# A change to a kernel

A Trainium2 kernel in Tile for eight cores. Each change is traced through the code before it is run; then its result is given, and at the end why.

## The inputs

From the reference program:

~~~python
D_MODEL = 1024
BATCH = 1
SEQ = 1024
DEPTH = 1
D_CONV = 512
CONV_K = 3
N_HEADS = 8
HEAD_DIM = 64
D_ATTN = N_HEADS * HEAD_DIM
N_IDX_HEADS = 8
IDX_DIM = 64
TOPK_MAX = 256
Q_BLOCK = 128
N_BUCKETS = 32
MAX_EXACT = 16
MAX_DISTANCE = 128
D_FF = -(-8 * D_MODEL // (3 * 256)) * 256
EPS = 1e-6
PROJ_SIZES = (
    D_CONV, D_CONV, D_CONV,
    D_ATTN, HEAD_DIM, HEAD_DIM,
    N_IDX_HEADS * IDX_DIM, IDX_DIM,
    N_IDX_HEADS,
    D_MODEL, D_MODEL,
)
N_PROJ = int(sum(PROJ_SIZES))
PROJ_SPLITS = [int(v) for v in np.cumsum(PROJ_SIZES)[:-1]]
DEPTH_2 = 2
N_A = DEPTH_2 // 2
N_B = DEPTH_2 - N_A
EXPAND = 2
A_WIDTH = EXPAND * D_MODEL
POOL_WINDOWS = (2, 4, 8, 16)
N_POOL_GROUPS = len(POOL_WINDOWS)
GROUP_WIDTH = A_WIDTH // N_POOL_GROUPS
N_HEADS_2 = D_MODEL // HEAD_DIM
N_KV_HEADS = max(1, N_HEADS_2 // 8)
GQA_GROUPS = N_HEADS_2 // N_KV_HEADS
B_WIDTH = N_HEADS_2 * HEAD_DIM
WINDOW = 128
BLOCK = 128
NEG_INF = -1e30
_drawn_inputs = setup_float32
def setup_float32(seed=0):
    out = dict(first_inputs(seed))
    for name, value in second_inputs(seed + 1).items():
        if name != "x":
            out[name + "_2"] = value
    return out
def setup_float32(seed=0):
    import zlib
    import numpy as np
    out = dict(_drawn_inputs(seed))
    spreads = {}
    factors = {'b_gate': 8.0,
     'g_ffn': 4.18,
     'g_final': 2.687,
     'norm_g_2': 4.14,
     'ada_b_2': 3.817,
     'a_scale_2': 3.036,
     'kv_norm_g_2': 8.0,
     'kv_ada_b_2': 8.0,
     'b_sinks_2': 37.023,
     'rel_bias_2': 3.197}
    for name, (base, spread) in spreads.items():
        noise = np.random.default_rng([zlib.crc32(name.encode()), seed]).standard_normal(out[name].shape)
        drawn = base * np.exp(spread * noise) if base else spread * noise
        out[name] = __import__('jax').numpy.asarray(drawn.astype(out[name].dtype))
    for name, factor in factors.items():
        out[name] = (out[name] * factor).astype(out[name].dtype)
    return out
def setup_inputs():
    return {k: jnp.asarray(v).astype(jnp.bfloat16) for k, v in setup_float32(0).items()}
~~~

## The kernel

This version passes the check below. Parts that the changes do not touch are left out, as marked.

~~~python
import math
import numpy as np
import ml_dtypes
import concourse.bass as bass
from concourse import mybir
from concourse.replica_groups import get_cc_xor_peer_info
BF = mybir.dt.bfloat16
F32 = mybir.dt.float32
H16 = mybir.dt.float16
AF = mybir.ActivationFunctionType
ALU = mybir.AluOpType
AX = mybir.AxisListType
P = 128
NEG = -1e30
ALL = ("core_a", "core_b", "hbm")
GROUPS = [list(range(8))]
def input_shard_spec():
    return {
        "x": (None, ALL, None),
        "ada_w_2": (None, None, ALL),
        "ada_b_2": (None, ALL),
        "kv_ada_w_2": (None, ALL),
        "kv_ada_b_2": (ALL,),
        "w_ffn_gate": (None, None, "hbm"),
        "w_ffn_up": (None, None, "hbm"),
        "w_ffn_down": (None, "hbm", None),
    }
def _bucket(n):
    n = np.maximum(n, 0)
    large = 16 + (np.log(np.maximum(n, 1).astype(np.float32) / np.float32(16))
                  / np.float32(math.log(8)) * np.float32(16)).astype(np.int32)
    return np.where(n < 16, n, np.minimum(large, 31)).astype(np.int64)
C_CM, C_FLAG, C_W = 0, 1024, 1036
C_BAND, C_BANDH = 0, 512
# ... lines 35 to 84 left out
N_BIS = 12
RING = 9
def kernel(tc, ins, outs):
# ... lines 88 to 95 left out
    with ExitStack() as es:
# ... lines 97 to 100 left out
        dp = es.enter_context(tc.tile_pool(name="dp", bufs=1, space=bass.MemoryType.DRAM))
        uid = [0]
        KO = (0, 5, 1, 6, 2, 7, 3, 4)
        def nm(s):
            uid[0] += 1
            return f"{s}_{uid[0]}"
        cur = [sb]
        def S(shape, dt=BF, name="t", tag=None, bufs=None):
            return cur[0].tile(shape, dt, name=nm(name), tag=tag or nm(name), bufs=bufs)
        def G(shape, dt=BF, name="t"):
            return sb.tile(shape, dt, name=nm(name), tag=nm(name))
        def T(shape, dt=BF, tag="t", bufs=None):
            return tmp.tile(shape, dt, name=nm(tag), tag=tag, bufs=bufs)
        def PS(shape, dt=F32):
            return ps.tile(shape, dt, name=nm("ps"), tag="ps")
        def PS2(shape=(P, 1024), dt=F32):
            return ps2.tile(list(shape), dt, name=nm("ps2"), tag="ps2")
        DEP = mybir.DependencyInfo(mybir.DependencyClass.Sync, mybir.DependencyReason.DATA)
        NOSYNC = mybir.DependencyInfo(mybir.DependencyClass.NoSync, mybir.DependencyReason.DATA)
        issued = []
        hold = []
        def wdma(out, in_):
            d = nc.sync.dma_start(out=out, in_=in_)
            if len(issued) >= 2:
                tc.add_manual_dep(d.ins, issued[-2].ins.name, DEP, reason="two loads in flight")
            while hold:
                tc.add_manual_dep(d.ins, getattr(hold[-1], 'ins', hold.pop()).name, DEP, reason="exchange first")
            issued.append(d)
        def W8(src2d, c0, n=512, k0=0, nk=8):
            t = wp.tile([P, nk, n], BF, name=nm("w"), tag="w")
            wdma(t[:], src2d.rearrange("(k p) f -> p k f", p=P)[:, k0:k0 + nk, c0:c0 + n])
            return t
        def W4(src2d, k0, nk=4):
            t = wp.tile([P, nk, 1024], BF, name=nm("w"), tag="w")
            wdma(t[:], src2d.rearrange("(k p) f -> p k f", p=P)[:, k0:k0 + nk, :])
            return t
        mm = nc.tensor.matmul
        V = nc.vector
# ... lines 139 to 149 left out
        V.memset(wz16[:], 0.0)
        def keep_warm(n):
            t = PS([P, 512])
            for _ in range(n):
                mm(t[:], lhsT=wz16[:, 0:P], rhs=wz16[:], start=True, stop=True)
# ... lines 155 to 157 left out
        w_kv1 = wp.tile([P, 8, 200], BF, name=nm("w"), tag="w")
# ... lines 159 to 163 left out
        ident, flip = st[:, 0:P], st[:, P:2 * P]
# ... lines 165 to 191 left out
        VT = G([P, 92], F32, "VT")
        def vec(name, k, n=1):
            return VT[:, off[name] + k:off[name] + k + n]
# ... lines 195 to 198 left out
        def newton(v):
            r = S([P, 1], F32, "rstd")
            w = S([P, 1], F32, "rw")
            it = S([P, 1], mybir.dt.int32, "ri")
            V.tensor_scalar(it[:], v.bitcast(mybir.dt.int32), 1, None, ALU.logical_shift_right)
            V.tensor_scalar(r[:].bitcast(mybir.dt.int32), it[:], -1.0, 1597463007.0, ALU.mult, ALU.add)
            for c in (3.0, 12.0):
                V.scalar_tensor_tensor(w[:], r[:], v, r[:], ALU.mult, ALU.mult)
                V.scalar_tensor_tensor(r[:], w[:], -c, r[:], ALU.add, ALU.mult)
            return r
        def sumsq(aps, accs):
            for a, c in zip(aps, accs):
                j = T([P, a.shape[-1]], BF, "junk")
                nc.scalar.activation(j[:], a, AF.Square, scale=0.5, accum_out=c)
        def rstd_halves(aps):
            ss = S([P, 2], F32, "ss")
            sumsq(aps, [ss[:, 0:1], ss[:, 1:2]])
            return rstd_of(ss)
        def rstd_of(ss):
            v = S([P, 1], F32, "rv")
            V.tensor_scalar(v[:], ss[:, 0:1], ss[:, 1:2], 256e-6, ALU.add, ALU.add)
            return newton(v[:])
        def pre(ss):
            v = S([P, 1], F32, "rv")
            V.tensor_scalar(v[:], ss[:, 0:1], ss[:, 1:2], 256e-6, ALU.add, ALU.add)
            return v
        def post_sum(v, last):
            v2 = S([P, 1], F32, "rv2")
            V.tensor_tensor(v2[:], v[:], last, ALU.add)
            return v2[:]
        def halves(t):
            return [t[:, 0:512], t[:, 512:1024]]
        def cast16(src):
            xn = T([P, 1024], H16, "xn")
            for a, b in zip(halves(xn), halves(src)):
                V.tensor_copy(a, b)
            return xn
        def scaleT(xn, r):
            dg = T([P, P], H16, "dg")
            V.tensor_scalar(dg[:], id16, r[:], None, ALU.mult)
            ta, tb, tc_ = PS([P, 4, P]), PS([P, 1, P]), PS([P, 3, P])
            for k in (0, 1, 2, 3, 5, 6, 7, 4):
                t = ta[:, k, :] if k < 4 else tb[:, 0, :] if k == 4 else tc_[:, k - 5, :]
                mm(t, lhsT=xn[:, k * P:(k + 1) * P], rhs=dg[:], start=True, stop=True)
            return ta, tb, tc_
        def transpose8(src_bf):
            tp = PS([P, 8, P], H16)
            for k in range(8):
                nc.tensor.transpose(tp[:, k, :], src_bf[:, k * P:(k + 1) * P], id16)
            return tp
        def gT(tp, name, out):
            ta, tb, tc_ = tp
            V.tensor_tensor(out[:, 0:4, :], ta[:], vec(name, 0, 4).unsqueeze(2).to_broadcast([P, 4, P]), ALU.mult)
            for k in range(5, 8):
                nc.scalar.activation(out[:, k, :], tc_[:, k - 5, :], AF.Copy, scale=vec(name, k))
            V.tensor_scalar(out[:, 4, :], tb[:, 0, :], vec(name, 4), None, ALU.mult)
        def modT(tp, A, B, out):
            ta, tb, tc_ = tp
            for k in range(4):
                V.tensor_scalar(out[:, k, :], ta[:, k, :], A[:, k:k + 1], B[:, k:k + 1], ALU.mult, ALU.add)
            for k in (5, 6, 7, 4):
                t = tb[:, 0, :] if k == 4 else tc_[:, k - 5, :]
                nc.scalar.activation(out[:, k, :], t, AF.Identity, bias=B[:, k:k + 1], scale=A[:, k:k + 1])
# ... lines 262 to 268 left out
        def dup(c):
            wd = T([P, 8, 2, 64], H16, "wd")
            V.tensor_copy(wd[:], w_kv1[:, :, c:c + 64].unsqueeze(2).to_broadcast([P, 8, 2, 64]))
            return wd
        def proj_dup(dst, wd):
            for k in KO:
                mm(dst, lhsT=wd[:, k, :, :].rearrange("p a b -> p (a b)"), rhs=hT[:, k, :], start=k == KO[0], stop=k == KO[-1])
        trig = [None]
        def gather(src, f, tag=None):
            ev = S([P, 8, f], H16, "ev", tag)
            with tc.collective(replica_groups=GROUPS, shared_outs=[ev[:]], sems=1) as cc:
                (recv,) = cc.sems
                cc.remote_dma_broadcast_einops(ev[:], src, remote_sem=recv, repeat="R p f -> S p R f")
                trig[0] = cc.last_trigger
                cc.wait_inc(recv, 16, acquire=[ev[:]])
            return ev
        def exchange(parts):
            with tc.collective(replica_groups=GROUPS, shared_outs=[d for d, _ in parts], sems=len(parts),
                               alternate_barrier_sems=True) as cc:
                for arm in tc.SwitchCoreId([mybir.EngineType.Pool], n=128):
                    pi = get_cc_xor_peer_info(arm.logical, 1, node_id_4=arm.node_id_4)
                    for sem, (d, s_) in zip(cc.sems, parts):
                        cc.remote_dma(d, s_, remote_sem=sem, pid=pi.peer_pid, routing_id=pi.peer_routing_id,
                                      dma_engine_mask=pi.peer_dma_mask)
                    n = pi.peer_dma_mask.bit_count()
                for sem, (d, _) in zip(cc.sems, parts):
                    cc.wait_inc(sem, n, acquire=[d])
# ... lines 296 to 315 left out
        def projT(dst, w, sc):
            pq = PS([P, 4, P])
            for i in range(4):
                for k in KO:
                    mm(pq[:, i, :], lhsT=w[:, k, i * P:(i + 1) * P], rhs=hT[:, k, :], start=k == KO[0], stop=k == KO[-1])
            for b in range(2):
                pr = slice(b * 64, b * 64 + 64)
                d = dst[pr].rearrange("p (a b) f -> p b a f", b=2)[:, b]
                if b or dst is qT:
                    nc.scalar.activation(d, pq[pr], AF.Copy, scale=sc)
                else:
                    V.tensor_scalar(d, pq[pr], sc, None, ALU.mult)
# ... lines 328 to 347 left out
        tc.add_manual_dep(d.ins, trig_ik.ins.name, DEP, reason="exchange first")
# ... lines 349 to 352 left out
        def s_qk(i):
            hf, h = i // 8, i % 8
            pr = slice((h % 2) * 64, (h % 2) * 64 + 64)
            dpb[i] = PS([P, 512])
            mm(dpb[i][:], lhsT=iqT[:, h, :], rhs=rot_ik[hf][:], start=True, stop=True)
        def s_relu(i):
            rl = rlb[i] = T([P, 512], H16, "rl", 4)
            if i and (i % 2 == 0 or i in (11, 13)):
                nc.scalar.activation(rl[:], dpb.pop(i)[:], AF.Relu)
            else:
                V.tensor_scalar(rl[:], dpb.pop(i)[:], 0.0, None, ALU.max)
        def s_sum(i):
            hf, h = i // 8, i % 8
            cs = slice(hf * 512, (hf + 1) * 512)
            mm(sc_ps[hf][:, cs], lhsT=diw[:, h, :], rhs=rlb.pop(i)[:], start=h == 0, stop=h == 7)
        def s_ext(hf):
            cs = slice(hf * 512, (hf + 1) * 512)
            V.tensor_tensor_reduce(s_sb[:, cs], sc_ps[hf][:, cs], cm[:, cs], 1.0, -3e38, ALU.add, ALU.max, ext[:, hf:hf + 1])
            V.tensor_reduce(ext[:, 2 + hf:3 + hf], sc_ps[hf][:, cs], AX.X, ALU.min)
# ... lines 372 to 397 left out
        r1p = PS([8, 384])
        mm(r1p[:], lhsT=rb1[:], rhs=st[0:32, 256:640], start=True, stop=True)
        r2p = PS([16, 384])
        mm(r2p[:], lhsT=rb2[:], rhs=st[0:33, 640:1024], start=True, stop=True)
        R1 = S([8, 384], H16, "R1")
        nc.scalar.activation(R1[:], r1p[:], AF.Copy)
        R2 = S([16, 384], BF, "R2")
        nc.scalar.activation(R2[:], r2p[:], AF.Copy)
        R1d = dp.tile([8, 384], H16, name="R1d", tag="R1d")
        R2d = dp.tile([16, 384], BF, name="R2d", tag="R2d")
# ... lines 408 to 413 left out
        lo = S([P, 1], F32, "lo")
        V.tensor_tensor(hi[:], ext[:, 0:1], ext[:, 1:2], ALU.max)
        V.tensor_tensor(lo[:], ext[:, 2:3], ext[:, 3:4], ALU.min)
        nrm = S([P, 1], F32, "nrm")
        V.tensor_scalar(nrm[:], hi[:], lo[:], 1e-30, ALU.subtract, ALU.max)
        V.reciprocal(nrm[:], nrm[:])
        nb = S([P, 1], F32, "nb")
        V.scalar_tensor_tensor(nb[:], lo[:], -1.0, nrm[:], ALU.mult, ALU.mult)
        s16 = S([P, 1024], H16, "s16")
        nc.scalar.activation(s16[:, 0:512], s_sb[:, 0:512], AF.Relu, bias=nb[:], scale=nrm[:])
        sc2 = T([P, 1024], F32, "ls")
        V.tensor_scalar(sc2[:, 0:512], s_sb[:, 512:1024], lo[:], lo[:], ALU.max, ALU.subtract)
        V.tensor_scalar(s16[:, 512:1024], sc2[:, 0:512], nrm[:], None, ALU.mult)
        sP = S([P, 1024], F32, "sP")
        nc.gpsimd.tensor_scalar(sP[:], s_sb[:], lo[:], -1.0, ALU.subtract, ALU.max)
        cjunk = S([P, 1024], BF, "cjunk")
        cnt = S([P, N_BIS], F32, "cnt")
# ... lines 431 to 435 left out
        for i in range(N_BIS):
            step = 2.0 ** -(i + 2)
            c = cnt[:, i:i + 1]
            V.tensor_scalar(cjunk[:], s16[:], mid[:], None, ALU.is_ge, ALU.add, accum_out=c)
            V.tensor_scalar(inc[:], c, 255.5, 2.0 * step, ALU.is_ge, ALU.mult)
            V.scalar_tensor_tensor(mid[:], inc[:], 0.0 if i == N_BIS - 1 else -step, mid[:], ALU.add, ALU.add)
        sm = S([P, 1024], F32, "sm", "sbuf0", 1)
        V.scalar_tensor_tensor(sm[:], s16[:], mid[:], sP[:], ALU.is_lt, ALU.mult)
        m8 = S([P, 8], F32, "m8")
        V.max(m8[:], sm[:])
        V.tensor_scalar(fail[:], cnt[:], 255.5, None, ALU.is_lt)
        V.tensor_tensor_reduce(fail[:], cnt[:], fail[:], 1.0, 248.0, ALU.mult, ALU.max, chi[:])
        j8 = S([P, 8], F32, "j8")
        thr = S([P, 1], F32, "thr")
        V.scalar_tensor_tensor(j8[:], flags[:, 4:12], chi[:], m8[:], ALU.is_equal, ALU.mult, accum_out=thr[:])
        V.tensor_scalar(thr[:], thr[:], flags[:, 1:2], flags[:, 2:3], ALU.mult, ALU.add)
        am = S([P, 1024], BF, "am")
# ... lines 453 to 455 left out
        for i in range(3):
            pc = PS([P, 4, P])
            for j in range(4):
                for k in KO:
                    mm(pc[:, j, :], lhsT=wc[i][:, k, j * P:(j + 1) * P], rhs=hT[:, k, :], start=k == KO[0], stop=k == KO[-1])
            pcv.append(pc)
            if i == 0:
                cb = S([P, 4, P], F32, "cb")
                nc.scalar.activation(cb[:], pc[:], AF.Copy)
            if i == 1:
                cc_sb = S([P, 4, P], F32, "cc_sb")
                nc.scalar.activation(cc_sb[:], pc[:], AF.Copy)
        uT = S([P, 4, P + 2], H16, "uT")
        cx_sb = T([P, 4, P], F32, "mb")
        nc.scalar.activation(cx_sb[:], pcv[2][:], AF.Copy)
        nc.gpsimd.tensor_tensor(uT[:, :, 2:P + 2], cc_sb[:], cx_sb[:], ALU.mult)
        uh = S([P, 4, 2], H16, "uh")
# ... lines 473 to 481 left out
        for q4 in range(4):
# ... lines 483 to 488 left out
            def gate_tanh(q4=q4, pg=pg):
                for j in range(4):
                    c = q4 * 4 + j
                    nc.scalar.activation(gth[:, c, :], pg[:, j, :], AF.Tanh, bias=hbg[:, c:c + 1], scale=0.5)
            if q4 < 3:
                gate_tanh()
# ... lines 495 to 500 left out
        ADA = ((ins["ada_w_2"][0], 0, 384), (ins["ada_w_2"][1], 384, 384), (ins["kv_ada_w_2"][:, :], 768, 256))
        def conv_out():
            yc = PS([P, 4, P])
            for j in range(4):
                for kk_ in range(3):
                    mm(yc[:, j, :], lhsT=dcw[:, kk_ * 4 + j, :], rhs=uT[:, j, kk_:kk_ + P], start=kk_ == 0, stop=kk_ == 2)
            yc_sb = T([P, 4, P], F32, "mb")
            nc.scalar.activation(yc_sb[:], yc[:], AF.Copy)
            nc.gpsimd.tensor_tensor(yaT[:], yc_sb[:], cb[:], ALU.mult)
        def branch_a(hf):
            pa = PS([P, 4, P])
            for j in range(4):
                for k in range(4):
                    mm(pa[:, j, :], lhsT=wba[:, k, (hf * 4 + j) * P:(hf * 4 + j + 1) * P], rhs=yaT[:, k, :],
                       start=k == 0, stop=k == 3)
            pa_sb = T([P, 4, P], F32, "sg")
            nc.scalar.activation(pa_sb[:], pa[:], AF.Copy)
            mA = mrgA[:, hf * 4:(hf + 1) * 4, :]
            nc.gpsimd.tensor_tensor(mA, gth[:, hf * 4:(hf + 1) * 4, :], pa_sb[:], ALU.mult)
            nc.gpsimd.tensor_tensor(mA, mA, pa_sb[:], ALU.add)
        def ada_out():
            ard = dp.tile([1, 1024], F32, name="ard", tag="ard")
            aal = dp.tile([8, 1024], F32, name="aal", tag="aal")
            nc.gpsimd.dma_start(out=ard[:], in_=arow[:])
            from concourse.kernels.custom_comms.mesh import tile_mesh_allgather_device
            tile_mesh_allgather_device(tc, aal[:], ard[:], replica_groups=GROUPS)
            return aal
# ... lines 528 to 535 left out
        def qk(h):
            pr = slice((h % 2) * 64, (h % 2) * 64 + 64)
            lg = lgs[h] = PS2()
            mm(lg[:, 0:512], lhsT=qT[:, h, :], rhs=rot_kv[:, 0:4, 0:P], start=True, stop=True)
            mm(lg[:, 512:1024], lhsT=qT[:, h, :], rhs=rot_kv[:, 4:8, 0:P], start=True, stop=False)
            mm(lg[:, 768:1024], lhsT=flip16, rhs=F1[:, h, :], start=False, stop=True)
        def soft(h):
            ls = T([P, 1024], F32, "ls")
            V.tensor_tensor_reduce(ls[:], lgs.pop(h)[:], am[:], -1.0, 3e38, ALU.add, ALU.min, nmx[:, h:h + 1])
            pe = pes[h] = T([P, 1024], H16, "pe")
            nc.scalar.activation(pe[:], ls[:], AF.Exp, bias=nmx[:, h:h + 1], scale=-1.0, accum_out=esum[:, h:h + 1])
        def turn(h):
            V.reciprocal(rs[:, h:h + 1], esum[:, h:h + 1])
            tp = transpose8(pes.pop(h))
            pT = pTs[h] = T([P, 8, P], H16, "pT")
            V.tensor_copy(pT[:], tp[:])
        def pv(h):
            pT = pTs.pop(h)
            for j in range(8):
                mm(o_ps[:, h, :], lhsT=pT[:, j, :], rhs=rot_kv[:, j, P:192], start=j == 0, stop=j == 7)
            nc.scalar.activation(at[:, h * 64:(h + 1) * 64], o_ps[:, h, :], AF.Copy, scale=rs[:, h:h + 1])
        def pair(k):
            atp = PS([P, P], H16)
            nc.tensor.transpose(atp[:], at[:, k * P:(k + 1) * P], id16)
            V.tensor_copy(atT[:, k, :], atp[:])
        def ada(u):
            i, k = u // 8, u % 8
            src, c0, n = ADA[i]
            if k == 0:
                was[i] = W8(src, 0, n)
                pas[i] = PS([1, n])
                mm(pas[i][:], lhsT=one[:], rhs=abr[:, c0:c0 + n], start=True, stop=False)
            mm(pas[i][:], lhsT=csT[:, k:k + 1], rhs=was[i][:, k, :], start=False, stop=k == 7)
            if k == 7:
                nc.scalar.activation(arow[:, c0:c0 + n], pas[i][:], AF.Copy)
        wbb, pbs = [], []
        HALVES = (slice(0, 512), slice(512, 1024))
        COLS = (slice(0, 512), slice(512, 768), slice(768, 1024))
        id2 = S([P, P], H16, "id2")
        nc.gpsimd.tensor_scalar(id2[:], id16, 2.0, None, ALU.mult)
        def wbb_part(ks, hf):
            if not wbb:
                wbb.append(W4(ins["w_branch_b"][0], 0))
            if len(pbs) == hf:
                pbs.append(PS2())
            for j in range(4):
                for k in ks:
                    mm(pbs[hf][:, j * P:(j + 1) * P], lhsT=wbb[0][:, k, (hf * 4 + j) * P:(hf * 4 + j + 1) * P],
                       rhs=atT[:, k, :], start=k == 0 and j == 0, stop=k == 3 and j == 3)
        with tc.manual_schedule(engines={mybir.EngineType.PE, mybir.EngineType.DVE, mybir.EngineType.Activation}):
# ... lines 586 to 596 left out
            for h in range(4):
# ... lines 598 to 601 left out
                if h < 2:
                    branch_a(h)
                else:
                    ada(u)
                    u += 1
# ... lines 607 to 628 left out
            po = [PS([P, c.stop - c.start]) for c in COLS]
            for p_, c in zip(po, COLS):
                mm(p_[:], lhsT=id2[:], rhs=xs[:, c], start=True, stop=False)
            for u in range(5, 8):
                ada(u)
            mT = [S([P, 2, P], H16, f"mT{i}") for i in range(4)]
            for q in range(4):
                qs = slice(q * 2, q * 2 + 2)
                mb = T([P, 2, P], F32, "mb")
                V.scalar_tensor_tensor(mb[:], gth[:, 8 + q * 2:10 + q * 2, :], 1.0,
# ... lines 639 to 641 left out
        def rowmm(lhs_list, src2d, post):
            nk = len(lhs_list)
            ws = {}
            for i, cs in enumerate(COLS):
                hf = cs.start // 512
                if hf not in ws:
                    ws[hf] = [W8(src2d, hf * 512, 512, k0, min(8, nk - k0)) for k0 in range(0, nk, 8)]
                wc_ = slice(cs.start - hf * 512, cs.stop - hf * 512)
                po = PS([P, cs.stop - cs.start])
                for k in range(nk):
                    mm(po[:], lhsT=lhs_list[k], rhs=ws[hf][k // 8][:, k % 8, wc_], start=k == 0, stop=k == nk - 1)
                post(i, cs, po)
# ... lines 654 to 656 left out
        with tc.manual_schedule(engines={mybir.EngineType.PE, mybir.EngineType.DVE, mybir.EngineType.Activation}):
            wo = [W8(ins["w_out"][0], hf * 512) for hf in range(2)]
            for kh in range(4):
                for p_, c in zip(po, COLS):
                    hf = c.start // 512
                    for k in range(kh * 2, kh * 2 + 2):
                        mm(p_[:], lhsT=mT[k // 2][:, k % 2, :], rhs=wo[hf][:, k, c.start - hf * 512:c.stop - hf * 512],
                           start=False, stop=k == 7)
            for i, (p_, c) in enumerate(zip(po, COLS)):
                j_ = T([P, c.stop - c.start], BF, "junk")
                nc.scalar.activation(j_[:], p_[:], AF.Square, scale=0.25, accum_out=ss1[:, i:i + 1])
                V.tensor_scalar(x116[:, c], p_[:], 0.5, None, ALU.mult)
            v1 = pre(ss1)
            r1 = newton(post_sum(v1, ss1[:, 2:3]))
            for p_, c in zip(po, COLS):
                nc.scalar.activation(x1[:, c], p_[:], AF.Copy, scale=0.5)
            for u in range(8, 24):
                ada(u)
        ph.close()
        ph = es.enter_context(ExitStack())
        cur[0] = ph.enter_context(tc.sbuf_pool(name="p2", bufs=1, reuse_waits="tile"))
        psb = ph.enter_context(tc.psum_pool(name="psb", bufs=4))
        h2T = S([P, 2, 8, P], H16, "h2T", "hA")
        gT(scaleT(x116, r1), "g_ffn", h2T[:, 0])
# ... lines 681 to 683 left out
        wgu = {}
        gu_done, act_done = [], []
        def gu(c, slots, pts):
            if c not in wgu:
                n = 512 if c < 8 else 384
                wg_, wu_ = W8(ins["w_ffn_gate"][0], P * c, n), W8(ins["w_ffn_up"][0], P * c, n)
                for i in range(n // P):
                    wgu[c + i] = (wg_, wu_, i * P)
            for w, pt in zip(wgu[c][0:2], pts):
                o0 = wgu[c][2]
                for k in KO:
                    i = mm(pt, lhsT=w[:, k, o0:o0 + P], rhs=h2T[:, slots, k, :], start=k == KO[0], stop=k == KO[-1])
                gu_done.append(i)
        def act(c, n, pg, pu):
            sg = T([P, 2, 2, P], F32, "sg")
            nc.scalar.activation(sg[:, 0:n], pg[:, 0:n], AF.Silu)
            act_done.append(V.tensor_tensor(fT[:, c:c + n], sg[:, 0:n], pu[:, 0:n], ALU.mult))
        early = [(PS([P, 2, 2, P]), PS([P, 2, 2, P])) for _ in range(2)]
        with tc.manual_schedule(engines={mybir.EngineType.PE}):
            for slot in range(2):
                for c in range(4):
                    gu(c, slice(slot, slot + 1), [t[:, c % 2, slot:slot + 1, :] for t in early[c // 2]])
                    if slot and c % 2:
                        act(c - 1, 2, *early[c // 2])
            for c in range(4, 11, 2):
                n = min(2, 11 - c)
                pts = PS([P, 2, 2, P]), PS([P, 2, 2, P])
                for i in range(n):
                    gu(c + i, slice(0, 2), [t[:, i] for t in pts])
                act(c, n, *pts)
        hold.append(gu_done[2])
        a64 = S([64, P], F32, "a64")
        nc.gpsimd.dma_start(out=a64[:], in_=aal[:].rearrange("s (c p) -> (s c) p", p=P))
        identf = S([64, 64], F32, "identf")
        nc.gpsimd.tensor_copy(identf[:], st[0:64, 0:64])
        aps = PS([P, 64], F32)
        nc.tensor.transpose(aps[:], a64[:], identf[:])
        aT = S([P, 8, 8], F32, "aT")
        V.tensor_copy(aT[:], aps[:].rearrange("p (s c) -> p s c", c=8))
        sh, sA = [], []
        for l in range(2):
            v24 = G([P, 24], F32, "v24")
            nc.gpsimd.tensor_copy(v24[:].rearrange("p (s c) -> p s c", c=3), aT[:, :, 3 * l:3 * l + 3])
            A = G([P, 8], F32, "A")
            V.scalar_tensor_tensor(A[:], v24[:, 8:16], 1.0, vec("norm_g_2", 8 * l, 8), ALU.add, ALU.mult)
            sh.append(v24)
            sA.append(A)
        vkv = G([P, 16], F32, "vkv")
        nc.gpsimd.tensor_copy(vkv[:].rearrange("p (s c) -> p s c", c=2), aT[:, :, 6:8])
# ... lines 733 to 735 left out
        nc.gpsimd.tensor_copy(a16[:], a64[:])
        def bcast(src, ident_, rows_, dt, name, tag=None, scale=1.0):
            g = S([P, 1024], dt, name, tag)
            n = src.shape[0]
            for hf in range(2):
                pb = PS([P, 512])
                for i in range(4):
                    r = rows_[hf * 4 + i]
                    mm(pb[:, i * P:(i + 1) * P], lhsT=ident_[0:n, r:r + 1].to_broadcast([n, P]), rhs=src[:], start=True, stop=True)
                nc.scalar.activation(g[:, hf * 512:(hf + 1) * 512], pb[:], AF.Copy, scale=scale)
            return g
        def gate_rows(l):
            return [8 * s_ + 3 * l + c for s_, c in ((5, 1), (5, 2), (6, 0), (6, 1), (6, 2), (7, 0), (7, 1), (7, 2))]
        gfin = bcast(V2, ident, [off["g_final"] + i for i in range(8)], BF, "gfin")
        snk = S([P, 16], BF, "snk")
        nc.gpsimd.dma_start(out=snk[:], in_=ins["b_sinks_2"][:, :].to_broadcast([P, 16]))
        F2 = S([P, 16, 256], BF, "F2")
        d = nc.gpsimd.dma_start(out=F2[:], in_=bass.AP(a2.tensor, a2.offset, [[1, P], [384, 16], [1, 256]]))
        tc.add_manual_dep(d.ins, act_done[0].ins.name, DEP, reason="exchange first")
        nc.gpsimd.tensor_scalar(F2[:, :, 0:P], F2[:, :, 0:P], flags[:, 3:4], None, ALU.add)
        x2 = S([P, 1024], F32, "x2", "res", 3)
        y2 = S([P, 1024], F32, "y2", "res", 3)
        ss = S([P, 6], F32, "ss6")
        def pair_rows(lhs, src2d, nk, add, post, fin):
            snd, rcv = S([P, 1024], F32, "snd", "snd"), S([P, 1024], F32, "rcv", "rcv")
            ws = []
            with tc.manual_schedule(engines={mybir.EngineType.PE, mybir.EngineType.DVE, mybir.EngineType.Activation}):
                for slot in (1, 0):
                    for i, cs in enumerate(HALVES if slot else COLS):
                        hf = cs.start // 512
                        wc_ = slice(cs.start - hf * 512, cs.stop - hf * 512)
                        if slot:
                            ws.append([W8(src2d, hf * 512, 512, k0, min(8, nk - k0)) for k0 in range(0, nk, 8)])
                        po = PS([P, cs.stop - cs.start])
                        for k in range(nk):
                            mm(po[:], lhsT=lhs(k, slot), rhs=ws[hf][k // 8][:, k % 8, wc_], start=k == 0, stop=k == nk - 1)
                        if slot:
                            nc.scalar.activation(snd[:, cs], po[:], AF.Copy)
                        else:
                            post(i, cs, po, rcv)
                    if slot:
                        exchange([(rcv[:, c], snd[:, c]) for c in HALVES])
                        for c in HALVES:
                            V.tensor_tensor(rcv[:, c], rcv[:, c], add[:, c], ALU.add)
                fin()
        haT = S([P, 8, P], H16, "haT", "hB")
        xb = S([P, 1024], F32, "xb", "res", 3)
        y16 = T([P, 1024], H16, "xn")
        va01 = S([P, 1], F32, "va01")
        vg01 = S([P, 1], F32, "vg01")
        def post_ffn(i, cs, po, rcv):
            if i == 2:
                V.tensor_scalar(va01[:], ss[:, 0:1], ss[:, 1:2], 256e-6, ALU.add, ALU.add)
                V.tensor_tensor(vg01[:], ss[:, 3:4], ss[:, 4:5], ALU.add)
            V.tensor_tensor(x2[:, cs], po[:], rcv[:, cs], ALU.add)
            V.tensor_tensor(y2[:, cs], x2[:, cs], gfin[:, cs], ALU.mult)
            sumsq([x2[:, cs], y2[:, cs]], [ss[:, i:i + 1], ss[:, 3 + i:4 + i]])
            V.tensor_copy(y16[:, cs], y2[:, cs])
        wide = []
        def norms():
            keep_warm(5)
            wide.append(bcast(a16, id16, gate_rows(0), H16, "gate", "gate"))
            wide.append(bcast(V2, ident, [off["final_g_2"] + i for i in range(8)], BF, "ffin"))
            va = S([P, 1], F32, "va")
            V.tensor_tensor(va[:], va01[:], ss[:, 2:3], ALU.add)
            vg = S([P, 1], F32, "vg")
            V.scalar_tensor_tensor(vg01[:], va[:], 1e-6, vg01[:], ALU.mult, ALU.add)
            V.tensor_tensor(vg[:], vg01[:], ss[:, 5:6], ALU.add)
            rab = newton(vg[:])
            modT(scaleT(y16, rab), sA[0], sh[0], haT)
            ra = newton(va[:])
            nc.gpsimd.tensor_scalar(xb[:], y2[:], ra[:], None, ALU.mult)
        pair_rows(lambda k, slot: fT[:, k, slot, :], ins["w_ffn_down"][0], 11, x1, post_ffn, norms)
        gate0, ffin = wide
        wa_in = ins["a_w_in_2"][0]
        u = S([P, 2048], H16, "u", "m0")
        for q4 in range(4):
            w = W8(wa_in, 512 * q4)
            pu = PS([P, 512])
            for k in KO:
                mm(pu[:], lhsT=haT[:, k, :], rhs=w[:, k, :], start=k == KO[0], stop=k == KO[-1])
            V.tensor_copy(u[:, q4 * 512:(q4 + 1) * 512], pu[:])
        hal = S([P, 2048], H16, "hal", "m1")
        with tc.collective(replica_groups=GROUPS, shared_outs=[hal[:]], sems=1) as cc:
            (recv,) = cc.sems
            cc.remote_dma_broadcast_einops(hal[:], u[112:128, :], remote_sem=recv, repeat="R p f -> S (R p) f")
            cc.wait_inc(recv, 16, acquire=[hal[:]])
        szT = S([P, 16, P], H16, "szT", "m2")
        for q4 in range(4):
# ... lines 825 to 829 left out
            nc.scalar.activation(szT[:, q4 * 4:(q4 + 1) * 4, :], pz[:], AF.Silu)
        nc.scalar.activation(warm[:], szT[:, 15, 0:1], AF.Exp)
        pT = S([P, 16, P], H16, "poolT", "m3")
        mAT = S([P, 16, P], H16, "mAT", "fT")
        for g in range(4):
            pp = PS([P, 4, P])
            for j in range(4):
                c = (g * 4 + j) * P
                mm(pp[:, j, :], lhsT=u[:, c:c + P], rhs=ct16[:, C_BAND + g * P:C_BAND + (g + 1) * P], start=True, stop=False)
                mm(pp[:, j, :], lhsT=hal[:, c:c + P], rhs=ct16[:, C_BANDH + g * P:C_BANDH + (g + 1) * P], start=False, stop=True)
            V.tensor_copy(pT[:, g * 4:(g + 1) * 4, :], pp[:])
        for g in range(4):
            if g % 2 == 0:
                wg_ = wp.tile([P, 8, 512], BF, name=nm("w"), tag="w")
# ... lines 844 to 849 left out
            for j in range(4):
                c = g * 4 + j
                V.scalar_tensor_tensor(mAT[:, c, :], py[:, j, :], vec("a_scale_2", c), szT[:, c, :], ALU.mult, ALU.mult)
        x3 = S([P, 1024], F32, "x3", "res", 3)
        v3 = []
        def post_pool(i, cs, po):
            if i == 2:
                v3.append(pre(ss3))
            t3 = T([P, cs.stop - cs.start], F32, "sg")
            V.tensor_tensor(t3[:], po[:], gate0[:, cs], ALU.mult)
            V.tensor_tensor(x3[:, cs], t3[:], xb[:, cs], ALU.add)
            sumsq([x3[:, cs]], [ss3[:, i:i + 1]])
            V.tensor_copy(x316[:, cs], x3[:, cs])
        ss3 = S([P, 3], F32, "ss3")
        hkT = S([P, 8, P], H16, "hkT", "hA")
        hbT = S([P, 8, P], H16, "hbT", "hB")
        x316 = T([P, 1024], H16, "xn")
        with tc.manual_schedule(engines={mybir.EngineType.PE, mybir.EngineType.DVE, mybir.EngineType.Activation}):
            rowmm([mAT[:, k, :] for k in range(16)], ins["a_w_out_2"][0], post_pool)
            gate1 = bcast(a16, id16, gate_rows(1), H16, "gate", "gate", 0.5)
            keep_warm(12)
            rc = newton(post_sum(v3[0], ss3[:, 2:3]))
            tp = scaleT(x316, rc)
            modT(tp, Akv, vkv, hkT)
            modT(tp, sA[1], sh[1], hbT)
        wkv = W8(ins["w_kv_2"][:, :], 0, 256)
        wkd = S([P, 8, 2, 2, 64], H16, "wkd", "m1")
        for kv in range(2):
            V.tensor_copy(wkd[:, :, kv, :, :], wkv[:, :, kv * 64:(kv + 1) * 64].unsqueeze(2).to_broadcast([P, 8, 2, 64]))
        pk = PS([P, 3, P])
        for kv in range(2):
            for k in KO:
                mm(pk[:, kv, :], lhsT=wkd[:, k, kv, :, :].rearrange("p a b -> p (a b)"), rhs=hkT[:, k, :],
                   start=k == KO[0], stop=k == KO[-1])
        for k in KO:
            mm(pk[:, 2, :], lhsT=hkT[:, k, :], rhs=wkv[:, k, P:256], start=k == KO[0], stop=k == KO[-1])
        pay2 = S([P, 3, P], H16, "pay2")
        V.tensor_copy(pay2[:], pk[:])
        ev2 = gather(pay2[:].rearrange("p a b -> p (a b)"), 384, "fT")
        cat = S([P, 3, 2, P], H16, "cat")
        nc.gpsimd.tensor_copy(cat[:, :, 1, :], pay2[:])
        V.tensor_copy(cat[:, :, 0, :], ev2[:, bass.ds(pidx, 1), :].rearrange("p o (a b) -> p (o a) b", a=3))
        wb = ins["b_w_in_2"][0]
        qbT = S([P, 8, P], H16, "qbT", "m2")
        for hf in range(2):
            w = W8(wb, hf * 512)
            pq = PS([P, 4, P])
            for j in range(4):
                for k in KO:
                    mm(pq[:, j, :], lhsT=w[:, k, j * P:(j + 1) * P], rhs=hbT[:, k, :], start=k == KO[0], stop=k == KO[-1])
            nc.scalar.activation(qbT[:, hf * 4:(hf + 1) * 4, :], pq[:], AF.Copy, scale=0.125)
        zr = S([P, 1024], F32, "zr", "m0")
        wz = [W8(wb, 1024 + hf * 512) for hf in range(2)]
        pzs = {}
        def b_z(u):
            hf, k = u // 8, u % 8
            if k == 0:
                pzs[hf] = PS([P, 512])
            pz = pzs[hf]
            mm(pz[:], lhsT=hbT[:, k, :], rhs=wz[hf][:, k, :], start=k == 0, stop=k == 7)
            if k == 7:
                cs = slice(hf * 512, (hf + 1) * 512)
                thz = T([P, 512], F32, "sg")
                nc.scalar.activation(thz[:], pz[:], AF.Tanh, scale=0.5)
                return lambda: V.scalar_tensor_tensor(zr[:, cs], thz[:], 1.0, pz[:], ALU.add, ALU.mult)
        snf = S([P, 16], F32, "snf")
        nc.gpsimd.tensor_copy(snf[:].rearrange("p (g b i) -> p g b i", b=2, i=2),
                              snk[:].rearrange("p (g i b) -> p g b i", b=2, i=2))
        nsn = S([P, 16], F32, "nsn")
        nc.gpsimd.tensor_scalar(nsn[:], snf[:], -1.0, None, ALU.mult)
        mx = S([P, 16], F32, "mx")
        es2 = S([P, 16], F32, "es2")
        den = S([P, 16], F32, "den")
        onT = [S([P, n, P], H16, f"onT{i}") for i, n in enumerate((4, 2, 2))]
        ovs = [psb.tile([P, n, 64], F32, name=nm("ov"), tag="psb") for n in (8, 4)]
        lgb, peb, ptb = {}, {}, {}
        x4 = S([P, 1024], F32, "x4", "res", 3)
        def PB(shape):
            return psb.tile(shape, H16, name=nm("psb"), tag="psb")
        GH = (slice(0, 8), slice(8, 12), slice(12, 16))
        def grp(un):
            return 0 if un < 4 else un // 2 - 1
        def head(un):
            kv, i = un // 4, un % 4
            return kv, kv * 8 + (i // 2) * 4 + i % 2, slice(un * 2, un * 2 + 2)
        def b_qk(un):
            kv, h0, _ = head(un)
            lg = lgb[un] = PS([P, 2, 256])
            mm(lg[:], lhsT=flip, rhs=F2[:, h0:h0 + 3:2, :], start=True, stop=False)
            pr = slice((un % 2) * 64, (un % 2) * 64 + 64)
            for i in range(2):
                mm(lg[:, i, :], lhsT=qbT[pr, h0 // 2 + i, :], rhs=cat[pr, kv, :, :], start=False, stop=i == 1)
        def b_soft(un):
            _, _, hs = head(un)
            lg = lgb.pop(un)
            V.tensor_reduce(mx[:, hs], lg[:], AX.X, ALU.max, negate=True)
            V.tensor_tensor(mx[:, hs], mx[:, hs], nsn[:, hs], ALU.min)
            pe = peb[un] = T([P, 2, 256], H16, "pe")
            for i in range(2):
                c = un * 2 + i
                nc.scalar.activation(pe[:, i, :], lg[:, i, :], AF.Exp, bias=mx[:, c:c + 1], accum_out=es2[:, c:c + 1])
        def b_turn(un):
            pe = peb.pop(un)
            tpp = PB([P, 2, 2, P])
            for i in range(2):
                for blk in range(2):
                    nc.tensor.transpose(tpp[:, i, blk, :], pe[:, i, blk * P:(blk + 1) * P], id16)
            pT2 = ptb[un] = T([P, 2, 2, P], H16, "pT")
            V.tensor_copy(pT2[:], tpp[:])
        def b_pv(un):
            kv, h0, _ = head(un)
            pT2 = ptb.pop(un)
            for i in range(2):
                for blk in range(2):
                    mm(ovs[grp(un)][:, h0 - GH[grp(un)].start + 2 * i, :], lhsT=pT2[:, i, blk, :], rhs=cat[:, 2, blk, kv * 64:(kv + 1) * 64],
                       start=blk == 0, stop=blk == 1)
        def b_sink(kv):
            hs = slice(kv * 8, kv * 8 + 8)
            nc.gpsimd.tensor_tensor(den[:, hs], snf[:, hs], mx[:, hs], ALU.add)
            nc.scalar.activation(den[:, hs], den[:, hs], AF.Exp)
        def b_zr(g, e):
            hs = GH[g]
            nh = hs.stop - hs.start
            dn = S([P, nh], F32, f"dn{g}")
            V.tensor_tensor(dn[:], es2[:, hs], den[:, hs], ALU.add)
            rden = S([P, nh], F32, f"rden{g}")
            V.reciprocal(rden[:].rearrange("p (g i b) -> p g b i", b=2, i=2),
                         dn[:].rearrange("p (g b i) -> p g b i", b=2, i=2))
            if g < 2:
                zgt.append(S([P, 16, 64], F32, f"zg{g}", ("snd", "rcv")[g]))
            zg = zgs[g] = zgt[min(g, 1)][:, (0, 0, 8)[g]:(0, 0, 8)[g] + nh, :]
            e.tensor_tensor(zg, zr[:, hs.start * 64:hs.stop * 64].rearrange("p (h d) -> p h d", d=64),
                            rden[:].unsqueeze(2).to_broadcast([P, nh, 64]), ALU.mult)
        def b_out(g):
            nh = GH[g].stop - GH[g].start
            on = ons[g] = T([P, nh * 64], H16, "on16")
            V.tensor_tensor(on[:].rearrange("p (h d) -> p h d", d=64), ovs[g][:], zgs[g], ALU.mult)
        def b_outT(g):
            n = (GH[g].stop - GH[g].start) // 2
            otp = PB([P, n, P])
            for k in range(n):
                nc.tensor.transpose(otp[:, k, :], ons[g][:, k * P:(k + 1) * P], id16)
            V.tensor_copy(onT[g][:], otp[:])
        zgt, zgs, ons, wob, pob = [], {}, {}, [], {}
        def b_wout(ks, pieces):
            for i in pieces:
                cs = COLS[i]
                hf = cs.start // 512
                if len(wob) == hf:
                    wob.append(W8(ins["b_w_out_2"][0], hf * 512))
                if i not in pob:
                    pob[i] = PS([P, cs.stop - cs.start])
                for k in ks:
                    g = 0 if k < 4 else k // 2 - 1
                    mm(pob[i][:], lhsT=onT[g][:, k - (0, 4, 6)[g], :],
                       rhs=wob[hf][:, k, cs.start - hf * 512:cs.stop - hf * 512], start=k == 0, stop=k == 7)
        hold.append(trig[0])
        with tc.manual_schedule(engines={mybir.EngineType.PE, mybir.EngineType.DVE, mybir.EngineType.Activation}):
            b_qk(0)
            b_qk(1)
            b_z(0)
            b_z(1)
            b_soft(0)
            b_qk(2)
            b_z(2)
            b_z(3)
            b_soft(1)
            u = 4
            for un in range(8):
                for _ in range(2):
                    if u < 16:
                        f = b_z(u)
                        if u == 7:
                            zr0 = f
                        if u == 15:
                            zr1 = f
                        u += 1
                b_turn(un)
                if un == 2:
                    b_sink(0)
                if un + 2 < 8:
                    b_soft(un + 2)
                if un == 2:
                    zr0()
                if un == 4:
                    b_zr(0, nc.gpsimd)
                if un + 3 < 8:
                    b_qk(un + 3)
                if un == 6:
                    ovs.append(psb.tile([P, 4, 64], F32, name=nm("ov"), tag="psb"))
                if un == 7:
                    b_wout((2, 3), (0,))
                b_pv(un)
                if un == 5:
                    b_out(0)
                    b_sink(1)
                    zr1()
                if un == 6:
                    b_zr(1, V)
                    b_out(1)
                    b_outT(0)
                    b_wout((0, 1), (0,))
            b_zr(2, V)
            b_out(2)
            b_outT(1)
            b_wout(range(4), (1, 2))
            b_outT(2)
            b_wout((4, 5), (0, 1, 2))
            b_wout((6, 7), (0, 1, 2))
            fo = S([P, 1024], BF, "fo")
            ss5 = S([P, 3], F32, "ss5")
            x4f = S([P, 1024], F32, "x4f", "res", 3)
            for i, cs in enumerate(COLS):
                t4 = T([P, cs.stop - cs.start], F32, "sg")
                V.tensor_tensor(t4[:], pob[i][:], gate1[:, cs], ALU.mult)
                (nc.gpsimd if i == 0 else V).tensor_tensor(x4[:, cs], t4[:], x3[:, cs], ALU.add)
                if i:
                    sumsq([x4[:, cs]], [ss5[:, i - 1:i]])
            sumsq([x4[:, COLS[0]]], [ss5[:, 2:3]])
            nc.gpsimd.tensor_tensor(x4f[:, 0:512], x4[:, 0:512], ffin[:, 0:512], ALU.mult)
            for cs in COLS[1:]:
                V.tensor_tensor(x4f[:, cs], x4[:, cs], ffin[:, cs], ALU.mult)
            rd = newton(post_sum(pre(ss5), ss5[:, 2:3]))
            V.tensor_scalar(fo[:, 0:512], x4f[:, 0:512], rd[:], None, ALU.mult)
            nc.scalar.activation(fo[:, 512:1024], x4f[:, 512:1024], AF.Copy, scale=rd[:])
        ev3 = [wp.tile([P, 7, 512], BF, name=nm("w"), tag="w") for _ in range(2)]
        hcs = [slice(0, 512), slice(512, 1024)]
        rows_out = outs[0][0].rearrange("(r p) f -> p r f", p=P)
        with tc.collective(replica_groups=GROUPS, shared_outs=[e[:] for e in ev3], sems=2,
                           alternate_barrier_sems=True) as cc:
            for arm in tc.SwitchCoreId([mybir.EngineType.Pool], n=128):
                rank = arm.logical % 8
                if rank:
                    pi = get_cc_xor_peer_info(arm.logical, rank, node_id_4=arm.node_id_4)
                    for hf in range(2):
                        cc.remote_dma(ev3[hf][:, rank - 1, :], fo[:, hcs[hf]], remote_sem=cc.sems[hf], pid=pi.peer_pid,
                                      routing_id=pi.peer_routing_id, dma_engine_mask=pi.peer_dma_mask)
                else:
                    cc.wait_entry_barrier(synchronizes=[e[:] for e in ev3])
                    n = sum(get_cc_xor_peer_info(arm.logical + r, r, node_id_4=arm.node_id_4).peer_dma_mask.bit_count()
# ... lines 1090 to 1096 left out
~~~

## The check

Each version is built for the chip and then run in the instruction-level simulator with its race detector on. The run must end, and the outputs must be finite and agree with the reference within bounds. A version can fail by a data race, a semaphore race, a deadlock, NaN or inf, wrong values, a read of memory that it has not written, or a refusal by the build. The simulator fills memory that was never written with NaN and refuses most reads of bytes that still belong to an earlier tile. Tile gives a tile its slot at its first write; tiles of one tag take their slots in the order in which the code first writes them, while other ready work may be reordered; a deadlock over slots is found when the kernel is built. The race detector takes semaphore waits and drains, with what follows from them, as order. Queue order serves between TensorE's matmuls and transposes, except in the row-tile case below; on another engine it does not order a compute instruction's write after an earlier compute instruction's read, whatever the distance. It also counts as data races, when nothing orders them, two engines on one PSUM bank and 32-partition quadrant, reads included; two matmuls from different row tiles of one tiling mode into one bank and quadrant; and two Pool instructions in which different Q7 cores both read or both write the same 16 partitions, the cores being counted from each operand's start partition. A wait on an engine's compute instruction covers its earlier compute instructions. Most reads of SBUF or PSUM bytes last written under another tensor's name are refused, padding included.

## Change 1, to the kernel above

~~~diff
--- before.py
+++ after.py
@@ -711,7 +711,7 @@
                 for i in range(n):
                     gu(c + i, slice(0, 2), [t[:, i] for t in pts])
                 act(c, n, *pts)
-        hold.append(gu_done[2])
+        hold.append(gu_done[4])
         a64 = S([64, P], F32, "a64")
         nc.gpsimd.dma_start(out=a64[:], in_=aal[:].rearrange("s (c p) -> (s c) p", p=P))
         identf = S([64, 64], F32, "identf")
@@ -792,8 +792,16 @@
             sumsq([x2[:, cs], y2[:, cs]], [ss[:, i:i + 1], ss[:, 3 + i:4 + i]])
             V.tensor_copy(y16[:, cs], y2[:, cs])
         wide = []
+        def flip2(uns):
+            hs = [slice(un // 4 * 8 + (un % 4 // 2) * 4 + un % 2, un // 4 * 8 + (un % 4 // 2) * 4 + un % 2 + 3, 2) for un in uns]
+            fs = [psb.tile([P, 2, 256], F32, name=nm("psb"), tag="psb") for _ in uns]
+            for f, h in zip(fs, hs):
+                mm(f[:], lhsT=flip, rhs=F2[:, h, :], start=True, stop=True)
+            for f, h in zip(fs, hs):
+                nc.gpsimd.tensor_copy(F2[:, h, :], f[:])
         def norms():
-            keep_warm(5)
+            flip2(range(4))
+            keep_warm(1)
             wide.append(bcast(a16, id16, gate_rows(0), H16, "gate", "gate"))
             wide.append(bcast(V2, ident, [off["final_g_2"] + i for i in range(8)], BF, "ffin"))
             va = S([P, 1], F32, "va")
@@ -867,7 +875,8 @@
         with tc.manual_schedule(engines={mybir.EngineType.PE, mybir.EngineType.DVE, mybir.EngineType.Activation}):
             rowmm([mAT[:, k, :] for k in range(16)], ins["a_w_out_2"][0], post_pool)
             gate1 = bcast(a16, id16, gate_rows(1), H16, "gate", "gate", 0.5)
-            keep_warm(12)
+            flip2(range(4, 8))
+            keep_warm(8)
             rc = newton(post_sum(v3[0], ss3[:, 2:3]))
             tp = scaleT(x316, rc)
             modT(tp, Akv, vkv, hkT)
@@ -935,19 +944,22 @@
         def b_qk(un):
             kv, h0, _ = head(un)
             lg = lgb[un] = PS([P, 2, 256])
-            mm(lg[:], lhsT=flip, rhs=F2[:, h0:h0 + 3:2, :], start=True, stop=False)
             pr = slice((un % 2) * 64, (un % 2) * 64 + 64)
             for i in range(2):
-                mm(lg[:, i, :], lhsT=qbT[pr, h0 // 2 + i, :], rhs=cat[pr, kv, :, :], start=False, stop=i == 1)
+                mm(lg[:, i, :], lhsT=qbT[pr, h0 // 2 + i, :], rhs=cat[pr, kv, :, :], start=True, stop=True)
         def b_soft(un):
-            _, _, hs = head(un)
+            _, h0, _ = head(un)
             lg = lgb.pop(un)
-            V.tensor_reduce(mx[:, hs], lg[:], AX.X, ALU.max, negate=True)
-            V.tensor_tensor(mx[:, hs], mx[:, hs], nsn[:, hs], ALU.min)
+            ls = T([P, 1024], F32, "ls")
             pe = peb[un] = T([P, 2, 256], H16, "pe")
             for i in range(2):
                 c = un * 2 + i
-                nc.scalar.activation(pe[:, i, :], lg[:, i, :], AF.Exp, bias=mx[:, c:c + 1], accum_out=es2[:, c:c + 1])
+                V.tensor_tensor_reduce(ls[:, i * 256:i * 256 + 256], lg[:, i, :], F2[:, h0 + 2 * i, :], -1.0, nsn[:, c:c + 1],
+                                       ALU.add, ALU.min, mx[:, c:c + 1])
+            for i in range(2):
+                c = un * 2 + i
+                nc.scalar.activation(pe[:, i, :], ls[:, i * 256:i * 256 + 256], AF.Exp, bias=mx[:, c:c + 1], scale=-1.0,
+                                     accum_out=es2[:, c:c + 1])
         def b_turn(un):
             pe = peb.pop(un)
             tpp = PB([P, 2, 2, P])
@@ -989,7 +1001,7 @@
             otp = PB([P, n, P])
             for k in range(n):
                 nc.tensor.transpose(otp[:, k, :], ons[g][:, k * P:(k + 1) * P], id16)
-            V.tensor_copy(onT[g][:], otp[:])
+            nc.scalar.activation(onT[g][:], otp[:], AF.Copy)
         zgt, zgs, ons, wob, pob = [], {}, {}, [], {}
         def b_wout(ks, pieces):
             for i in pieces:
@@ -1014,16 +1026,10 @@
             b_z(2)
             b_z(3)
             b_soft(1)
-            u = 4
+            b_z(4)
+            b_z(5)
+            u = 6
             for un in range(8):
-                for _ in range(2):
-                    if u < 16:
-                        f = b_z(u)
-                        if u == 7:
-                            zr0 = f
-                        if u == 15:
-                            zr1 = f
-                        u += 1
                 b_turn(un)
                 if un == 2:
                     b_sink(0)
@@ -1033,26 +1039,33 @@
                     zr0()
                 if un == 4:
                     b_zr(0, nc.gpsimd)
+                if un == 5:
+                    zr1()
+                    b_out(0)
+                    b_sink(1)
                 if un + 3 < 8:
                     b_qk(un + 3)
+                for _ in range(2):
+                    if u < 16:
+                        f = b_z(u)
+                        if u == 7:
+                            zr0 = f
+                        if u == 15:
+                            zr1 = f
+                        u += 1
+                if un < 6:
+                    b_pv(un)
                 if un == 6:
                     ovs.append(psb.tile([P, 4, 64], F32, name=nm("ov"), tag="psb"))
-                if un == 7:
-                    b_wout((2, 3), (0,))
-                b_pv(un)
-                if un == 5:
-                    b_out(0)
-                    b_sink(1)
-                    zr1()
-                if un == 6:
-                    b_zr(1, V)
-                    b_out(1)
+                    b_pv(6)
+                    b_zr(1, nc.gpsimd)
                     b_outT(0)
-                    b_wout((0, 1), (0,))
+            b_pv(7)
+            b_out(1)
             b_zr(2, V)
             b_out(2)
+            b_wout(range(4), (0, 1, 2))
             b_outT(1)
-            b_wout(range(4), (1, 2))
             b_outT(2)
             b_wout((4, 5), (0, 1, 2))
             b_wout((6, 7), (0, 1, 2))
@@ -1060,9 +1073,9 @@
             ss5 = S([P, 3], F32, "ss5")
             x4f = S([P, 1024], F32, "x4f", "res", 3)
             for i, cs in enumerate(COLS):
-                t4 = T([P, cs.stop - cs.start], F32, "sg")
-                V.tensor_tensor(t4[:], pob[i][:], gate1[:, cs], ALU.mult)
-                (nc.gpsimd if i == 0 else V).tensor_tensor(x4[:, cs], t4[:], x3[:, cs], ALU.add)
+                t4 = T([P, 1024], F32, "ls")[:, 0:cs.stop - cs.start] if i == 0 else T([P, 256], F32, "sg")
+                V.tensor_tensor(t4[:, 0:cs.stop - cs.start], pob[i][:], gate1[:, cs], ALU.mult)
+                (nc.gpsimd if i == 0 else V).tensor_tensor(x4[:, cs], t4[:, 0:cs.stop - cs.start], x3[:, cs], ALU.add)
                 if i:
                     sumsq([x4[:, cs]], [ss5[:, i - 1:i]])
             sumsq([x4[:, COLS[0]]], [ss5[:, 2:3]])
~~~

### Trace

1. Hunks in order.
   - `hold.append(gu_done[4])`: a later FFN matmul becomes the dependency source of the next weight load.
   - `flip2(uns)` added: allocates `psb` tiles [P, 2, 256] F32 (2 KiB, one bank each), flips `F2[:, h, :]` into them by matmul, then copies them back into `F2` with `nc.gpsimd.tensor_copy`.
   - `norms`: calls `flip2(range(4))` and uses `keep_warm(1)`.
   - After `gate1`: `flip2(range(4, 8))` and `keep_warm(8)`.
   - `b_qk`: the flip matmul is gone, and the two logit matmuls become start/stop groups of their own.
   - `b_soft`: new `ls` tile, `tensor_tensor_reduce` with `F2`, and `Exp` with scale -1.
   - `b_outT`: evacuation moves from Vector to Scalar.
   - Unit loop reordered: `b_z`, `zr1`, `b_out`, `b_sink`, `b_pv`, `b_zr(1, nc.gpsimd)`, `b_wout`.
   - Tail: `t4` for piece 0 moves to tag "ls", and the others use "sg".

2. `hold`. `gu` appends to `gu_done` once per (w, pt) pair, so the first call adds entries 0 and 1, the second 2 and 3, the third 4 and 5. Index 4 is the gate matmul of slot 0, c = 2. The list has far more than five entries at that point. `wdma` attaches the edge to the next load issued, which is `w_ffn_down` in `pair_rows`. That matmul belongs to FFN work traced earlier and needs no `w_ffn_down` weights, so no cycle arises.

3. `flip2` indices. For un = 0, the base is 0 and the slice is 0:3:2, heads 0 and 2. For un = 1, the base is 1, heads 1 and 3. For un = 3, 4 + 1 = 5 gives heads 5 and 7. For un = 4, the base is 8. For un = 7, 8 + 4 + 1 = 13 gives heads 13 and 15. `head(un)` gives the same `h0`, so the eight units cover all sixteen heads once. `F2` is written by `dma_start` and adjusted by `nc.gpsimd.tensor_scalar(F2[:, :, 0:P], ...)` before both calls.

4. `flip2` matmul: `mm(f[:], lhsT=flip, rhs=F2[:, h, :], start=True, stop=True)`. The output is 2 x 256 = 512 fp32 columns, exactly one 2 KiB bank. The operands are those of the removed line in `b_qk`, both in SBUF. The call takes four `psb` tiles and the pool was made with `bufs=4`. Could the four wait for a slot? `ovs` is first written in `b_pv`, after both calls, so all four are free at un = 0..3. The second call reuses them after the first call's readers.

5. `flip2` copy-back: `nc.gpsimd.tensor_copy(F2[:, h, :], f[:])`. Where does `f` live? It comes from `psb.tile(...)`, and `psb = ph.enter_context(tc.psum_pool(name="psb", bufs=4))`, so `f` is a PSUM tile. The source operand of a Pool instruction is therefore in PSUM. The Trainium skill's PSUM page states that GpSimd can neither read nor write PSUM, that it has no PSUM port, and that a GpSimd op with a PSUM operand fails the BIR verifier with "GPSIMD Instructions cannot access PSUM". The engine is named outright, so no automatic engine choice can divert it to Vector or Scalar. Is the rule limited to some dtypes or shapes? It is stated for any GpSimd op with a PSUM operand. Does surrounding code read PSUM from Pool anywhere? `conv_out` first does `nc.scalar.activation(yc_sb[:], yc[:], AF.Copy)` and only then `nc.gpsimd.tensor_tensor(yaT[:], yc_sb[:], ...)`; `branch_a` likewise goes through `pa_sb`. Those Pool operands are SBUF tiles, so they are no precedent. The line is reached at trace time: `norms` is passed as `fin` and called unconditionally in `pair_rows`, with `flip2(range(4))` as its first line. This is a refusal by the build, four instructions in the first call and four in the second.

6. `b_qk` and `b_soft`. The two matmuls write disjoint 256-column halves of one bank. The second `start=True` clears written-bits of the bank, but the first half has no further accumulation, so its data stay. The reduce form equals that in `soft`: (lg + F2) * -1, minimum seeded here by `nsn[:, c:c+1]`, giving `mx` = min(-max, -sink). `Exp` with scale -1 and bias `mx` gives exp(logit - max). The vector op reads one PSUM tensor (`lg`) and one SBUF tensor (`F2`), which is legal. Whether the seed may be a [P, 1] operand is not shown by the earlier call, which passes a float; this stays open.

7. Loop order. `u` starts at 6. un = 0 runs 6 and 7, so `zr0` is set; un = 4 runs 14 and 15, so `zr1` is set. `zr0()` is called at un = 2 and `zr1()` at un = 5, both after assignment. `b_sink(0)` at un = 2 needs softs 0 to 3: 0 and 1 precede the loop, 2 and 3 come at un = 0 and 1. `b_sink(1)` at un = 5 follows `b_soft(7)` of the same trip. `b_out(0)` at un = 5 follows `b_pv(0..3)` and `b_zr(0)`.

8. `b_zr(1, nc.gpsimd)` reads `zr`, `rden` and writes `zg`, all from `S`, thus SBUF and legal for Pool. `ovs[2]` is added at un = 6, before `b_pv(6)`; `ovs[0]` has its last read in `b_out(0)` at un = 5, which frees a slot. `b_outT` on Scalar reads PSUM H16, a legal read. In the tail, `t4` for i = 0 is a 512-wide slice of an "ls" tile, and the others are 256 wide; `pob` is read only by Vector there.

9. Weighing. The reordered loop and the new softmax arithmetic hold on the lines shown, with one open point on the seed operand. The Pool copy from a PSUM tile does not depend on any schedule, and a build check precedes any simulated race or value. The forecast is that the build refuses the kernel at `nc.gpsimd.tensor_copy(F2[:, h, :], f[:])`.

Verdict before the run: the build refuses it (chance of passing: 3 in 100).

### Result

The version was refused by the build.

~~~text
ValueError: I-2212 (InstTensorCopy): ins[0], tensor 'psb_402_2204', is in PSUM, which the Pool engine (nc.gpsimd) cannot read or write, and the compiler refuses it. Issue this instruction on nc.vector or nc.scalar, or give it a tensor in SBUF
~~~

## Trying a fix

Step 5 of the trace found this fault. The message names InstTensorCopy with ins[0] 'psb_402_2204' in PSUM on Pool: the `f[:]` operand of `nc.gpsimd.tensor_copy(F2[:, h, :], f[:])`. Moving that copy to Vector repairs both calls of `flip2`.

~~~diff
--- before.py
+++ after.py
@@ -799,5 +799,5 @@
                 mm(f[:], lhsT=flip, rhs=F2[:, h, :], start=True, stop=True)
             for f, h in zip(fs, hs):
-                nc.gpsimd.tensor_copy(F2[:, h, :], f[:])
+                V.tensor_copy(F2[:, h, :], f[:])
         def norms():
             flip2(range(4))
~~~

Vector may read PSUM and write the bf16 tile in SBUF, so the refusal goes in both calls. The copies join a hand-ordered Vector queue, but wait only on matmuls placed earlier, and four `psb` tiles fit four slots. The other Pool operands the change brings are SBUF tiles. What remains is the [P, 1] seed of `tensor_tensor_reduce`, and slot order in the rearranged unit loop, whose live `psb` tiles count to at most four. Passing is the likelier outcome. Chance of passing: 84 in 100.

The patched version passed the check.

The run confirms that both `flip2` calls build with the copy on Vector and that the rest of the change passes with it; the patched version was not run on a chip. The patch cures the fault. It gives up only Pool as the engine of these copies, which now take places in the hand-ordered Vector queue. The message also names `nc.scalar`. No hunk was tested alone.

## Why change 1 failed

Pool has no path to PSUM, for reads or for writes. That rule decides the case; the Trainium skill's PSUM page and the message both state it. Before the change nothing copied the flipped bias out of PSUM: the flip matmul opened the accumulation group of each `lg` in `b_qk`, and Vector and Scalar alone read the result.

On a chip. The build refuses this version, so no program exists and nothing reaches a chip.

The trace in hindsight. The forecast was right. Step 5 decided it and holds, as does its count of four copies per call. Step 6 left one doubt, whether `nsn[:, c:c + 1]` may seed the reduce. The patched version keeps that line and passed the check, so the build accepts it and the outputs agree with the reference within bounds. The patched version also keeps the loop order of steps 7 and 8. Step 2 takes the next load to be `w_ffn_down`, though a few lines before it are left out.

To carry over. When a change puts an instruction on `nc.gpsimd`, trace each of its operands back to the pool that made it, since Pool can neither read nor write a tile from a PSUM pool.
